# A change to a kernel

A Trainium2 kernel in raw Bass. Each change is traced through the code before it is run; then its result is given, and at the end why.

## The inputs

From the reference program:

~~~python
D_MODEL = 1024
BATCH = 1
SEQ = 1024
DEPTH = 2
GRID_W = 64
CTX_LEN = 256
HEAD_DIM = 64
ATT_WIDTH = D_MODEL // 2
ATT_HEADS = ATT_WIDTH // HEAD_DIM
LRU_WIDTH = D_MODEL // 2
LRU_BLOCKS = 8
LRU_BLOCK = LRU_WIDTH // LRU_BLOCKS
LRU_CONV = 4
LRU_PAD = (2, 1)
LRU_C = 8.0
IN_WIDTH_EVEN = 3 * ATT_WIDTH + 2 * LRU_WIDTH
WIN_ROWS_MAX = 8
WIN_COLS = 16
Q_ROWS = 2
SC_WIDTH = D_MODEL
SC_CONV = 3
SC_PAD = (1, 1)
FFN_HIDDEN = ((8 * D_MODEL + 3 * 256 - 1) // (3 * 256)) * 256
N_EVEN = (DEPTH + 1) // 2
N_ODD = DEPTH // 2
EPS = 1e-6
kernel_name = "hybrid_na_rglru_shortconv_dit"
_drawn_inputs = setup_inputs
def setup_inputs(seed: int = 0) -> dict:
    key = jax.random.key(seed)
    ks = iter(jax.random.split(key, 32))
    D = D_MODEL
    f32 = jnp.float32
    def nrm(shape, s):
        return s * jax.random.normal(next(ks), shape, f32)
    u = jax.random.uniform(next(ks), (N_EVEN, 2, LRU_WIDTH), f32, minval=0.9, maxval=0.999)
    p = u ** (1.0 / LRU_C)
    lam = jnp.log(p) - jnp.log1p(-p)
    return {
        "x": nrm((BATCH, SEQ, D), 1.0),
        "c": nrm((BATCH, D), 1.0),
        "ctx": nrm((BATCH, CTX_LEN, D), 1.0),
        "c_ctx": nrm((D,), 1.0),
        "mod_w": nrm((DEPTH, D, 6 * D), D ** -0.5),
        "mod_b": nrm((DEPTH, 6 * D), 0.02),
        "norm1_g": 1.0 + nrm((DEPTH, D), 0.05),
        "norm2_g": 1.0 + nrm((DEPTH, D), 0.05),
        "ffn_w_gu": nrm((DEPTH, D, 2 * FFN_HIDDEN), D ** -0.5),
        "ffn_w_down": nrm((DEPTH, FFN_HIDDEN, D), FFN_HIDDEN ** -0.5),
        "e_w_in": nrm((N_EVEN, D, IN_WIDTH_EVEN), D ** -0.5),
        "e_w_out": nrm((N_EVEN, ATT_WIDTH + LRU_WIDTH, D), (ATT_WIDTH + LRU_WIDTH) ** -0.5),
        "e_conv_w": nrm((N_EVEN, LRU_CONV, LRU_WIDTH), LRU_CONV ** -0.5),
        "e_conv_b": nrm((N_EVEN, LRU_WIDTH), 0.02),
        "e_lru_wr": nrm((N_EVEN, 2, LRU_BLOCKS, LRU_BLOCK, LRU_BLOCK), LRU_BLOCK ** -0.5),
        "e_lru_br": nrm((N_EVEN, 2, LRU_WIDTH), 0.02),
        "e_lru_wi": nrm((N_EVEN, 2, LRU_BLOCKS, LRU_BLOCK, LRU_BLOCK), LRU_BLOCK ** -0.5),
        "e_lru_bi": nrm((N_EVEN, 2, LRU_WIDTH), 0.02),
        "e_lru_lam": lam,
        "e_rpb": nrm((N_EVEN, ATT_HEADS, 2 * WIN_ROWS_MAX - 1, 2 * WIN_COLS - 1), 0.1),
        "o_w_in": nrm((N_ODD, D, 3 * SC_WIDTH), D ** -0.5),
        "o_conv_w": nrm((N_ODD, SC_CONV, SC_WIDTH), SC_CONV ** -0.5),
        "o_w_out": nrm((N_ODD, SC_WIDTH, D), SC_WIDTH ** -0.5),
        "final_g": 1.0 + nrm((D,), 0.05),
    }
def setup_inputs(seed=0):
    import zlib
    import numpy as np
    out = dict(_drawn_inputs(seed))
    spreads = {}
    factors = {'norm2_g': 2.744, 'e_lru_br': 8.0, 'e_lru_bi': 8.0, 'e_rpb': 8.0}
    for name, (base, spread) in spreads.items():
        noise = np.random.default_rng([zlib.crc32(name.encode()), seed]).standard_normal(out[name].shape)
        drawn = base * np.exp(spread * noise) if base else spread * noise
        out[name] = jnp.asarray(drawn.astype(out[name].dtype))
    for name, factor in factors.items():
        out[name] = (out[name] * factor).astype(out[name].dtype)
    return out
~~~

## The kernel

This version passes the check below. Parts that the changes do not touch are left out, as marked.

~~~python
from contextlib import ExitStack
import concourse.bass as bass
from concourse import mybir
ALU = mybir.AluOpType
ACT = mybir.ActivationFunctionType
AX_X = mybir.AxisListType.X
F32 = mybir.dt.float32
F32R = mybir.dt.float32r
P = 128
EPS = 1e-6
FAR = 1e30
GRID = 64
HALF = 512
UNIT = 1024
class Steps:
    def __init__(self, eng, sem):
        self.eng, self.sem, self.n, self.base = eng, sem, 0, 0
    def run(self, ins):
        ins.then_inc(self.sem, 1)
        self.n += 1
        self.eng.wait_ge(self.sem, self.base + self.n)
    def begin_loop(self, i, per):
        self.start, self.base, self.per = self.n, i * per, per
    def end_loop(self, rounds):
        assert self.n - self.start == self.per, (self.n - self.start, self.per)
        self.n, self.base = self.start + rounds * self.per, 0
def backbone(nc, t):
    x, context, out = t["x"], t["ctx"], t["out"]
    _, SEQ, D = x.shape
    CTX = context.shape[1]
    FT = D // P
    TT = SEQ // P
    CT = CTX // P
    KEYS = CTX + SEQ
    LT = t["e_conv_b"].shape[1] // P
# ... lines 36 to 42 left out
    with es:
        def sem(name):
            return es.enter_context(nc.semaphore(name))
        def keep(name, shape, dt=F32):
            return es.enter_context(nc.sbuf_tensor(name, shape, dt))
        def at(kb, name, shape, dt=F32):
            with ExitStack() as s:
                if kb:
                    s.enter_context(nc.sbuf_tensor("below_" + name, [P, int(kb * 256)], F32))
                return s.enter_context(nc.sbuf_tensor(name, shape, dt))
        h_spill = nc.dram_tensor("h_spill", (P, FT, SEQ), F32, kind="Internal").ap()
        q_spill = nc.dram_tensor("q_spill", (LT, P, SEQ), F32, kind="Internal").ap()
        k_spill = nc.dram_tensor("k_spill", (LT, P, KEYS), F32, kind="Internal").ap()
        v_spill = nc.dram_tensor("v_spill", (P, TT + CT, LT * P), F32, kind="Internal").ap()
# ... lines 57 to 74 left out
        mod_ring = at(0, "mod_ring", [P, 4, UNIT])
        mod_row = at(16, "mod_row", [2, 2, UNIT])
        act_lo = keep("act_lo", [P, FT, SEQ], F32R)
        w_hi4 = keep("w_hi4", [P, 4, UNIT], F32R)
        w_lo4 = keep("w_lo4", [P, 4, UNIT], F32R)
        raw = keep("raw", [P, 2, UNIT])
# ... lines 81 to 85 left out
        par = keep("par", [P, 124])
        cond = keep("cond", [P, FT, 2])
        gains = keep("gains", [P, 5, FT])
        half_b = keep("half_b", [P, 16])
        sp2 = keep("sp2", [P, 8])
        sp4 = keep("sp4", [P, 8])
# ... lines 92 to 97 left out
        w_hi2 = at(32, "w_hi2", [P, 2, UNIT], F32R)
        w_lo2 = at(40, "w_lo2", [P, 2, UNIT], F32R)
# ... lines 100 to 104 left out
        x_in = at(32, "x_in", [P, TT + CT, D])
# ... lines 106 to 113 left out
        mod_in_f = at(88, "mod_in_f", [P, 2, UNIT])
        mod_acc_f = at(60, "mod_acc_f", [P, UNIT])
# ... lines 116 to 119 left out
        z_f = at(88, "z_f", [P, 2, HALF])
        t_pad = at(92, "t_pad", [P, SEQ + 2])
        gain_diag = at(60, "gain_diag", [P, FT, P])
        fin_rows = at(88, "fin_rows", [P, 2, D])
        lru_r = at(0, "lru_r", [P, 2, KEYS])
# ... lines 125 to 135 stand in the diff
        ctx_lo = at(88, "ctx_lo", [P, FT, CTX], F32R)
        EDGE = 14 * GRID
        MID = 10 * GRID
        WIDE = MID + CTX
        assert WIDE == 896 and WIDE <= UNIT
        q_st = at(0, "q_st", [P, 2, SEQ], F32R)
        k_hi = at(8, "k_hi", [P, 2, KEYS], F32R)
        k_lo = at(18, "k_lo", [P, 2, KEYS], F32R)
# ... lines 144 to 147 left out
        v_hi = at(80.5, "v_hi", [P, 2, TT + CT, P], F32R)
        v_lo = at(90.5, "v_lo", [P, 2, TT + CT, P], F32R)
        k_raw0 = at(85.5, "k_raw0", [P, KEYS])
        q_raw0 = at(95.5, "q_raw0", [P, SEQ])
        bank = es.enter_context(nc.psum_tensor("bank", [P, 8, HALF], F32))
# ... lines 153 to 155 left out
        U_P = 0
        U_V = U_P + 4 * LT
        U_O = U_V + 4
# ... lines 159 to 162 left out
        s_par, s_ident, s_turn, s_par_t = sem("par_landed"), sem("ident_made"), sem("x_turned"), sem("par_turned")
        s_cond, s_param = sem("cond_ready"), sem("par_placed")
        s_x = [sem(f"x_landed{j}") for j in range(TT + CT)]
        s_xpa, s_xpd = sem("x_placed_by_act"), sem("x_placed_by_dve")
# ... lines 167 to 172 stand in the diff
        s_hi, s_split = sem("unit_hi"), sem("unit_split")
        s_sq, s_sum, s_ss, s_sqrt, s_rstd = sem("squared"), sem("summed"), sem("sumsq_in_psum"), sem("rms_ready"), sem("diag_ready")
        s_bc, s_scal, s_nhi, s_norm = sem("rstd_spread"), sem("scaled_ready"), sem("normed_hi"), sem("norm_done")
        s_spill, s_reload = sem("h_spilled"), [sem(f"h_reloaded{j}") for j in range(3)]
        s_proj, s_projev = sem("proj_done"), sem("proj_evacuated")
        s_qk = sem("qk_stored")
        s_pad, s_conv = sem("pads_zero"), sem("x_convolved")
        s_gw, s_gwz = sem("gate_w_landed"), sem("gate_w_zero")
        s_gate, s_gatev = sem("gate_done"), sem("gate_evacuated")
# ... lines 182 to 184 left out
        s_v, s_vev = sem("v_done"), sem("v_evacuated")
        s_ylh, s_yll = sem("lru_hi"), sem("lru_lo")
        s_rpb, s_zero = sem("rpb_padded"), sem("zero_row_ready")
        s_wide = sem("bias_widened")
# ... lines 189 to 195 stand in the diff
        s_pt = sem("probs_turned")
        s_pth, s_ptl = sem("turned_hi"), sem("turned_lo")
        s_pv, s_yf, s_yh, s_yl = sem("pv_done"), sem("y_scaled"), sem("y_hi"), sem("y_lo")
        s_out, s_hup = sem("out_done"), sem("h_updated")
# ... lines 200 to 208 left out
        def alone(eng):
            eng.sem_inc(s_alone, 1)
# ... lines 211 to 220 left out
        PAR = dict(n1=0, n2=16, nf=32, conv_w=40, conv_b=56, br=60, bi=68, lam=76, short_w=84, c=108)
        def window(b):
            lo = [min(max(r - 4, 0), SEQ // GRID - 8) for r in (2 * b, 2 * b + 1)]
            return lo[0] * GRID, lo[0] != lo[1]
        V_TILES = TT + CT
        V_ORDER = list(range(TT, V_TILES)) + list(range(TT))
# ... lines 227 to 229 left out
        def slots(b):
            first, count = window(b)[0] // P, 4 + window(b)[1]
            labels = [c if b < 4 else TT - 1 - c for c in range(first, first + count)]
            return {0 if n == LABELS - 1 else n: r for r, n in enumerate(labels)}
        def spans(half):
# ... lines 235 to 239 left out
            return out_[:3] + [(5 + x, TT + x, 0, 4) for x in range(CT)] + out_[3:]
# ... lines 241 to 260 left out
        def _(sp):
            w_in, w_out = t["e_w_in"][0], t["e_w_out"][0]
            AW = LT * P
            def load_unit(u, parity, src):
                if not isinstance(u, int) or u >= 2:
                    sp.wait_ge(s_split, u - 1)
                    if not isinstance(u, int):
                        alone(sp)
                dst = raw[:, parity, :]
                if len(src.shape) == 3:
                    dst = dst.rearrange("p (k m) -> p k m", k=src.shape[1])
                sp.dma_start(dst, src).then_inc(s_raw[parity], 16)
            def column_unit(w, col):
                return w[:, bass.ds(col, P)].rearrange("(k p) m -> p k m", p=P)
# ... lines 275 to 290 left out
            order_p = (3 * AW, 0, AW, 4 * AW)
            for j in range(2):
                load_unit(j, j, column_unit(w_in, order_p[j]))
# ... lines 294 to 297 left out
            for j in range(2, 4):
                load_unit(j, j % 2, column_unit(w_in, order_p[j]))
            mod_w = t["mod_w"].rearrange("l (k p) (w n) -> l w k p n", p=P, n=UNIT)
            for c in range(2):
                for k in range(FT):
                    sp.wait_ge(s_modmm, c * FT + k + 1)
                    sp.dma_start(mod_ring[:, k % 4, :], mod_w[0, c, k]).then_inc(s_mod[k % 4], 16)
            def load_mod(ring, layer, which, n, k):
                sp.wait_ge(s_macc, 8 * n + (k + 1))
                if not isinstance(n, int):
                    alone(sp)
                sp.dma_start(ring[:, k % 2, :], mod_w[layer, bass.ds(which, 1), k].rearrange("a p n -> p (a n)")).then_inc(s_mu[k % 2], 16)
            for head in range(HEADS):
                src = bass.AP(tensor=rpb_pad.tensor, offset=PAD + head * NR * NC + NC // 2, ap=[[NC, NR], [-1, GRID], [1, GRID]])
# ... lines 312 to 314 left out
            def load_gates(i):
                for d in range(2):
                    for g, w in enumerate((t["e_lru_wr"], t["e_lru_wi"])):
                        for a in range(2):
# ... lines 319 to 339 stand in the diff
                    sp.dma_start(bias_t[64 * a:64 * a + 64, head % 2, 0:EDGE].rearrange("p (j c) -> p j c", c=GRID),
                                 rpb_wide[head, 1 - a:15 - a].rearrange("j c k -> c j k")).then_inc(s_braw, 16)
            def load_head(head):
                pair, hh = divmod(head, 2)
                k_to, q_to = (k_raw0, q_raw0) if head < 2 else (k_raw, q_raw)
                for a in range(2):
                    half = slice(64 * a, 64 * a + 64)
                    sp.dma_start(k_to[half, :], k_spill[pair, 64 * hh:64 * hh + 64, :]).then_inc(s_hraw, 16)
                    sp.dma_start(q_to[half, :], q_spill[pair, 64 * hh:64 * hh + 64, :]).then_inc(s_hraw, 16)
            def load_values(pair):
                sp.dma_start(v_raw[:], v_spill[:, :, pair * P:(pair + 1) * P]).then_inc(s_vraw, 16)
            for j in range(2):
                load_unit(U_O + j, j % 2, column_unit(w_out, j * P))
            sp.wait_ge(s_wide, 16 * HEADS)
            sp.wait_ge(s_qk, 16 + 80 * LT)
            sp.wait_ge(s_rfree, 1 + LT)
            sp.wait_ge(s_v, CT)
            load_head(0)
# ... lines 358 to 364 stand in the diff
            load_bias(1)
            for j in range(LT):
                sp.dma_start(r_f[:, j, :], r_spill[j]).then_inc(s_rin, 16)
            for head in range(2, HEADS):
                if head % 2 == 0:
                    sp.wait_ge(s_vp, head // 2)
# ... lines 371 to 381 left out
            for j in range(2, 2 * FT):
                load_unit(U_O + j, j % 2, column_unit(w_out, (j % FT) * P))
            def ffn_loads(layer, u0, i, mod=None):
                gu, down = t["ffn_w_gu"][layer], t["ffn_w_down"][layer]
                for j, off in enumerate((0, HID, P, HID + P)):
                    load_unit(6 * i + (u0 + j), j % 2, column_unit(gu, i * (2 * P) + off))
                    if mod is not None:
                        for k in (2 * j, 2 * j + 1):
                            load_mod(mod_in_f, 1, mod, mod + LT, k)
                for j in range(2):
                    load_unit(6 * i + (u0 + 4 + j), j % 2, down[bass.ds(i * (2 * P) + j * P, P), :])
            ffn_loads(0, U_F0, 0)
            with sp.Fori(1, 1 + MODS) as i:
                ffn_loads(0, U_F0, i, i - 1)
            with sp.Fori(1 + MODS, ROUNDS) as i:
                ffn_loads(0, U_F0, i)
            with sp.Fori(0, FT // 2) as i:
                for j, off in enumerate((D, 2 * D, 0, D + P, 2 * D + P, P)):
                    load_unit(8 * i + (U_S + j), j % 2, column_unit(t["o_w_in"][0], i * (2 * P) + off))
                for j in range(2):
                    load_unit(8 * i + (U_S + 6 + j), j % 2, t["o_w_out"][0][bass.ds(i * (2 * P) + j * P, P), :])
            with sp.Fori(0, ROUNDS) as i:
# ... lines 404 to 411 left out
        def _(pool):
            steps = Steps(pool, s_bstep)
            steps.run(nc.gpsimd.memset(ident[:], 0.0))
# ... lines 415 to 422 left out
            def split(u, slot, parity, free=None):
# ... lines 424 to 427 left out
                nc.gpsimd.tensor_tensor(w_hi, raw[:, parity, :], ones[:, 0:1].to_broadcast([P, UNIT]),
                                        ALU.mult).then_inc(s_hi, 1)
                pool.wait_ge(s_hi, u + 1)
                nc.gpsimd.tensor_tensor(w_lo, raw[:, parity, :], w_hi, ALU.subtract).then_inc(s_split, 1)
# ... lines 432 to 441 left out
            for lo, w in ((0, 2), (CTX + 2, 3), (KEYS + 5, 1)):
                nc.gpsimd.memset(x_pad[:, lo:lo + w], 0.0).then_inc(s_pad, 1)
# ... lines 444 to 472 left out
            def split_head(head):
# ... lines 474 to 478 left out
                high(k_hi[:, slot, :], k_from[:], KEYS).then_inc(s_hstep, 1)
# ... lines 480 to 485 left out
            def split_values(pair):
                slot = pair % 2
                pool.wait_ge(s_vraw, 16 * (pair + 1))
                if pair >= 2:
                    pool.wait_ge(s_pv, 4 * (pair - 1))
                src, hi, lo = (a.rearrange("p t c -> p (t c)") for a in (v_raw[:, :, :], v_hi[:, slot], v_lo[:, slot]))
                steps.run(high(hi, src, KEYS))
                nc.gpsimd.tensor_tensor(lo, src, hi, ALU.subtract).then_inc(s_vp, 1)
# ... lines 494 to 529 left out
        def _(pe):
# ... lines 531 to 553 left out
            def mod_totals(n, acc):
                pe.wait_ge(s_macc, 8 * n + 10)
                for m in range(FT):
                    mm = pe.matmul(bank[:, 7, m:m + 1], acc[:, m * P:(m + 1) * P], ones[:, 0:1], start=True, stop=True)
                mm.then_inc(s_mfin, 1)
            def out_groups(n0, group, norm=None, mod=None):
                for idx in range(16):
# ... lines 561 to 563 left out
                    if mod is not None and idx == 12:
                        mod_totals(mod, mod_acc_f)
# ... lines 566 to 572 left out
            pe.sem_inc(s_mfin, 1)
# ... lines 574 to 578 left out
            for tt in range(TT + CT):
# ... lines 580 to 589 left out
            pe.wait_ge(s_xpa, TT + CT)
            pe.wait_ge(s_xpd, TT + CT)
            between = {8: (norm_sum, 0), 10: (norm_spread, 0), 11: (norm_sum, 1), 13: (norm_spread, 1), 14: (norm_sum, 2)}
            for u in range(2 * FT):
                c, k = divmod(u, FT)
                pe.wait_ge(s_mod[k % 4], c * 32 + 16 * (k // 4 + 1))
                for a in range(2):
                    mm = pe.matmul(bank[0:2, 2 * c + a, :], cond[:, k, :], mod_ring[:, k % 4, a * HALF:(a + 1) * HALF],
# ... lines 598 to 612 left out
            def project_in(i):
                for g, (unit, part) in enumerate(GROUPS):
                    if part == 0:
                        pe.wait_ge(s_split, 4 * i + unit + 1)
                    pe.wait_ge(s_projev, 10 * i + g + 1)
                    if part == 2:
                        mm = columns(bank[:, g % 5, 0:CTX], unit, ctx_hi, ctx_lo, slice(0, CTX), N_CTX)
# ... lines 620 to 656 stand in the diff
                k0, wide = window(b)
                if b == 0:
                    pe.wait_ge(s_hd, hd + 1)
                if s >= 2:
                    pe.wait_ge(s_min, s - 1)
# ... lines 662 to 666 left out
                for dst, src, n in parts:
                    out_ = bank_f[:, o + dst:o + dst + n]
# ... lines 669 to 671 left out
            def turn_probs(s):
                p, w, of = probs[s % 3], width(s), slots(s % TT)
# ... lines 674 to 676 left out
                for n in range(4):
                    mm = pe.transpose(bank[:, 4, n * P:(n + 1) * P], p[:, of[n] * P:(of[n] + 1) * P], ident[:])
# ... lines 679 to 681 left out
                if 4 in of:
                    pe.transpose(bank[:, 5, 0:P], p[:, of[4] * P:(of[4] + 1) * P], ident[:])
                for x in range(CT):
# ... lines 685 to 694 left out
            def values(g, part):
                slot, buf, every = g // 4 % 2, g % 2, spans(g % 2)
                if part == 0:
                    pe.wait_ge(s_ptl, 8 * g + 8)
                    if g % 4 == 0:
                        pe.wait_ge(s_vp, g // 4 + 1)
# ... lines 701 to 718 left out
            def project_out(half, m, dst):
                slot = (half * FT + m) % 4
                pe.wait_ge(s_split, U_O + half * FT + m + 1)
# ... lines 722 to 731 left out
            def ffn_round(layer, i, u0, norm_in, norm_out=None, mod=None, first=False):
                q0 = 4 * ROUNDS * layer
                for q in range(4):
                    half, tile = divmod(q, 2)
                    pe.wait_ge(s_hidf, 4 * i + (q0 + q + 1))
                    for a in range(2):
                        if half == 0:
                            pe.wait_ge(s_split, 6 * i + (u0 + 2 * tile + a + 1))
# ... lines 740 to 743 left out
                def down(half, m, dst):
                    if m == 0:
                        pe.wait_ge(s_split, 6 * i + (u0 + 6))
# ... lines 747 to 760 left out
            def short_round(i, norm_out=None, first=False):
                for tile in range(2):
                    n = 4 * i + 2 * tile
                    for g, (unit, half) in enumerate(((0, 0), (1, 0), (0, 1), (1, 1), (2, 0), (2, 1))):
                        if half == 0:
                            pe.wait_ge(s_split, 8 * i + (U_S + 3 * tile + unit + 1))
# ... lines 767 to 776 left out
                def down(half, m, dst):
                    if m == 0:
                        pe.wait_ge(s_split, 8 * i + (U_S + 8))
# ... lines 780 to 816 left out
        def _(act):
# ... lines 818 to 824 left out
            def rms(n):
                act.wait_ge(s_ss, n + 1)
                nc.scalar.activation(std[:, 0, 0:NORMS[n][2] // P], bank[:, 7, 0:NORMS[n][2] // P], ACT.Sqrt,
                                     bias=eps_t[:, 0:1], scale=1.0 / D).then_inc(s_sqrt, 1)
            def modulate(n, f):
# ... lines 830 to 834 left out
                nc.scalar.activation(normed[:, f % 2, 0:w], scaled[:, f % 2, 0:w], ACT.Identity, bias=b, scale=g)
                dst = (ctx_hi if n == N_CTX else act_hi)[:, f, cols(n)]
                nc.scalar.activation(dst, scaled[:, f % 2, 0:w], ACT.Identity, bias=b, scale=g).then_inc(s_nhi, 1)
# ... lines 838 to 853 left out
            act.sem_inc(s_gatev, 3)
            act.sem_inc(s_qk, 16)
            for tt in range(TT + CT):
# ... lines 857 to 861 left out
            for j in range(2):
                nc.scalar.activation(cond[:, :, j], par[:, PAR["c"] + j * FT:PAR["c"] + (j + 1) * FT], ACT.Silu).then_inc(s_cond, 1)
            for tt in range(TT + CT):
                dst = h[:, 0:4, tt * P:(tt + 1) * P] if tt < TT else ctx_t[:, 0:4, (tt - TT) * P:(tt - TT + 1) * P]
                act.wait_ge(s_turn, 2 * tt + 1)
                nc.scalar.copy(dst, bank[:, 2 * (tt % 2), :].rearrange("p (f c) -> p f c", c=P)).then_inc(s_xpa, 1)
            act.wait_ge(s_xpa, TT + CT)
            act.wait_ge(s_xpd, TT + CT)
            act.wait_ge(s_const, 1)
            nc.scalar.activation(sp_t[:, 1, :], sp_t[:, 0, :], ACT.Exp, scale=-1.0).then_inc(s_act, 1)
# ... lines 872 to 876 left out
            for c in range(2):
                act.wait_ge(s_modmm, 4 + FT * (c + 1))
                for a in range(2):
                    nc.scalar.copy(mod_row[:, c, a * HALF:(a + 1) * HALF], bank[0:2, 2 * c + a, :]).then_inc(s_modrow, 1)
            act.dma_start(h_spill, h[:, :, :]).then_inc(s_spill, 16)
            act.wait_ge(s_const, 2)
            for n in (0, 1, 2):
                for f in range(FT):
                    modulate(n, f)
# ... lines 886 to 892 stand in the diff
                for g, (unit, part) in enumerate(GROUPS[:8]):
                    out_of(g)
                    w = CTX if part == 2 else HALF
                    if unit == 0:
                        dst = 2 if part == 2 else CTX + 5 + part * HALF
                        nc.scalar.copy(x_pad[:, dst:dst + w], bank[:, g % 5, 0:w]).then_inc(s_projev, 1)
                        continue
                    if g == 1:
                        act.wait_ge(s_qk, 80 * i + 16)
                    o = 2 * (unit - 1) + part
# ... lines 903 to 912 stand in the diff
                    nc.scalar.activation(g_gelu[:, (g - 8) * HALF:(g - 7) * HALF], bank[:, g % 5, :],
# ... lines 914 to 943 stand in the diff
                nc.scalar.activation(probs[s % 3][:, 0:w], probs[s % 3][:, 0:w], ACT.Exp, bias=low_all[:, s:s + 1], scale=-1.0,
                                     accum_out=sums[:, s:s + 1]).then_inc(s_exp, 1)
            def turned_high(s):
# ... lines 947 to 953 stand in the diff
                nc.scalar.copy(pt[:, 0:4, :], bank[:, 4, :].rearrange("p (c n) -> p c n", n=P)).then_inc(s_pth, 1)
                act.wait_ge(s_pt, 2 * s + 2)
                nc.scalar.copy(pt[:, lo:7, :], bank[:, 5, (lo - 4) * P:3 * P].rearrange("p (c n) -> p c n", n=P)).then_inc(s_pth, 1)
            def inverse_rows(g):
# ... lines 958 to 961 left out
                nc.scalar.copy(inv_rows[rows, :], bank[rows, 7, :]).then_inc(s_invr, 1)
            def y_high(g):
                act.wait_ge(s_yf, g + 1)
                nc.scalar.copy(act_hi[block_of(g)], y_f[block_of(g)]).then_inc(s_yh, 1)
# ... lines 966 to 976 left out
            def ffn_round(layer, i):
                q0 = 4 * ROUNDS * layer
                for q in range(4):
# ... lines 980 to 984 left out
                    nc.scalar.copy(hid_hi[:, tile, half * HALF:(half + 1) * HALF], hid_f[:, q % 2, :]).then_inc(s_hidh, 1)
            with act.Fori(0, ROUNDS - 1) as i:
# ... lines 987 to 990 left out
            def short_round(i):
                for tile in range(2):
                    n = 4 * i + 2 * tile
                    for half in range(2):
                        act.wait_ge(s_sg, 12 * i + (6 * tile + 2 * half + 1))
                        nc.scalar.copy(cg_sb[:, half, :], bank[:, 2 * half, :]).then_inc(s_cg, 1)
                    for half in range(2):
                        act.wait_ge(s_zf, n + half + 3)
                        nc.scalar.copy(z_hi[:, tile, half * HALF:(half + 1) * HALF], z_f[:, half, :]).then_inc(s_zh, 1)
            with act.Fori(0, FT // 2 - 1) as i:
# ... lines 1001 to 1003 left out
            with act.Fori(0, ROUNDS - 1) as i:
# ... lines 1005 to 1007 left out
            for tt in range(TT):
# ... lines 1009 to 1012 left out
                nc.scalar.activation(fin_rows[:, tt % 2, 0:HALF], bank[:, 2 * (tt % 2), :], ACT.Copy,
                                     scale=fin_scale[:, tt:tt + 1]).then_inc(s_fra, 1)
        @block.vector
        def _(dve):
            steps = Steps(dve, s_dve)
            V = nc.vector
            def add_squares(n, f):
# ... lines 1020 to 1025 left out
                else:
                    dve.wait_ge(s_sum, 8 * n + f)
                    V.tensor_tensor(sumsq[:, 0:w], sumsq[:, 0:w], sq[:, f % 2, 0:w], ALU.add).then_inc(s_sum, 1)
            def inverse_rms(n):
# ... lines 1030 to 1036 left out
                steps.run(V.reciprocal(std[:, 1, 0:w], std[:, 0, 0:w]))
                for j in range(w):
                    last = V.tensor_scalar(diag[:, j, :], ident[:], std[:, 1, j:j + 1], None, ALU.mult)
                last.then_inc(s_rstd, 1)
            def scale(n, f):
# ... lines 1042 to 1045 left out
                V.tensor_tensor(scaled[:, f % 2, 0:w], src[:, f, cols(n)], bank[:, SPREAD[n], 0:w], ALU.mult).then_inc(s_scal, 1)
# ... lines 1047 to 1051 left out
            def apply_norm(n, between=lambda f: None):
                scale(n, 0)
                scale(n, 1)
                for f in range(FT):
                    low(n, f)
                    if f + 2 < FT:
                        scale(n, f + 2)
                    between(f)
            def update(n0, idx, gate):
                half, m = divmod(idx, FT)
                dve.wait_ge(s_out, n0 + idx + 1)
                dst = h[:, m, half * HALF:(half + 1) * HALF]
                V.scalar_tensor_tensor(out=dst, in0=bank[:, 4 + m % 2, :], scalar=mods[:, gate, m:m + 1], in1=dst,
                                       op0=ALU.mult, op1=ALU.add).then_inc(s_hup, 1)
            def mod_unit(n, k, ring, acc):
                dve.wait_ge(s_mu[k % 2], 64 * n + 16 * (k // 2 + 1))
                if k == 0:
                    dve.wait_ge(s_mfin, n + 1)
                    ins = V.tensor_scalar(acc[:], ring[:, 0, :], cond[:, 0, 0:1], None, ALU.mult)
                else:
                    dve.wait_ge(s_macc, 8 * n + (k + 2))
                    ins = V.scalar_tensor_tensor(out=acc[:], in0=ring[:, k % 2, :], scalar=cond[:, k, 0:1], in1=acc[:],
                                                 op0=ALU.mult, op1=ALU.add)
                ins.then_inc(s_macc, 1)
            def mod_set(n, row):
                dve.wait_ge(s_mfin, n + 2)
                V.tensor_tensor(mods[:, bass.ds(row, 1), :].rearrange("p a f -> p (a f)"), bank[:, 7, 0:FT],
                                mod_bias[:, bass.ds(row, 1), :].rearrange("p a f -> p (a f)"), ALU.add).then_inc(s_mset, 1)
            def set_gains(*sets):
                for k, src, which, g in sets:
                    last = V.scalar_tensor_tensor(out=gains[:, k, :], in0=src[:, which, :], scalar=1.0, in1=par[:, g:g + FT],
                                                  op0=ALU.add, op1=ALU.mult)
# ... lines 1084 to 1111 left out
            for s, credits in ((s_conv, 1), (s_lru, 1), (s_macc, 2), (s_hup, 2),
# ... lines 1113 to 1115 left out
            V.tensor_copy(par[:], bank[:, 0, 0:124]).then_inc(s_param, 1)
            V.tensor_copy(mod_bias[:, :, :].rearrange("p a f -> p (a f)"), bank[:, 0, 128:224]).then_inc(s_param, 1)
            for tt in range(TT + CT):
                dst = h[:, 4:8, tt * P:(tt + 1) * P] if tt < TT else ctx_t[:, 4:8, (tt - TT) * P:(tt - TT + 1) * P]
                dve.wait_ge(s_turn, 2 * tt + 2)
                V.tensor_copy(dst, bank[:, 2 * (tt % 2) + 1, :].rearrange("p (f c) -> p f c", c=P)).then_inc(s_xpd, 1)
            dve.wait_ge(s_param, 2)
            lam = par[:, PAR["lam"]:PAR["lam"] + 8]
            steps.run(V.tensor_scalar(sp_t[:, 2, :], lam, -1.0, None, ALU.mult))
            V.tensor_tensor(sp_t[:, 0, :], sp_t[:, 2, :], lam, ALU.max).then_inc(s_const, 1)
            steps.run(V.tensor_scalar(half_b[:], par[:, PAR["br"]:PAR["br"] + 16], 0.5, None, ALU.mult))
# ... lines 1127 to 1130 left out
            for c in range(2):
                dve.wait_ge(s_modt, c + 1)
                summed = bank[:, 4, 2 * c * FT:2 * (c + 1) * FT].rearrange("p (m j) -> p m j", j=2)
                for j, dst in enumerate((mods, mods_ctx)):
                    V.tensor_tensor(dst[:, c, :], summed[:, :, j], mod_bias[:, c, :], ALU.add).then_inc(s_modset, 1)
            dve.wait_ge(s_modset, 2 * 2)
            set_gains((0, mods, SC1, PAR["n1"]), (1, mods_ctx, SC1, PAR["n1"]))
# ... lines 1138 to 1141 left out
            steps.run(V.tensor_scalar(y2, e, 2.0, None, ALU.add))
            steps.run(V.reciprocal(y, y2))
            steps.run(V.tensor_tensor(y, e, y, ALU.mult))
            steps.run(V.tensor_tensor(y2, y, y, ALU.mult))
            steps.run(V.tensor_scalar(acc, y2, 1.0 / 17, 1.0 / 15, ALU.mult, ALU.add))
            for k in (13, 11, 9, 7, 5, 3, 1):
                steps.run(V.tensor_tensor(acc, acc, y2, ALU.mult))
                steps.run(V.tensor_scalar(acc, acc, 1.0 / k, None, ALU.add))
            steps.run(V.tensor_tensor(acc, acc, y, ALU.mult))
            steps.run(V.tensor_scalar(sp_t[:, 2, :], sp_t[:, 2, :], 0.0, 2.0, ALU.max, ALU.mult))
            steps.run(V.scalar_tensor_tensor(out=sp2[:], in0=acc, scalar=4.0, in1=sp_t[:, 2, :], op0=ALU.mult, op1=ALU.add))
# ... lines 1153 to 1176 stand in the diff
                    if d == 0:
                        steps.run(V.tensor_tensor_scan(Q, R, I, 0.0, ALU.mult, ALU.add))
                    else:
# ... lines 1180 to 1201 stand in the diff
            def logits(s):
                hd, b = divmod(s, TT)
                k0, wide = window(b)
                w = width(s)
                o = 2 * (s % 2) * HALF
                at0 = EDGE if wide else (k0 - 2 * b * GRID) + 6 * GRID
# ... lines 1208 to 1212 left out
                steps.run(V.tensor_tensor_reduce(out=probs[s % 3][:, w:w + CTX], in0=bank_f[:, o + w:o + w + CTX],
                                                 in1=zero[:, 0:1].to_broadcast([P, CTX]), scale=1.0, scalar=FAR, op0=ALU.add,
                                                 op1=ALU.min, accum_out=low_ctx[:, s:s + 1]))
                V.tensor_tensor_reduce(out=probs[s % 3][:, 0:w], in0=bank_f[:, o:o + w], in1=bias_t[:, hd % 2, at0:at0 + w],
                                       scale=1.0, scalar=low_ctx[:, s:s + 1], op0=ALU.add, op1=ALU.min,
# ... lines 1218 to 1221 left out
            def turned_low(s):
                g, i = divmod(s, 4)
                lo = 4 if window(s % TT)[1] else 5
                for n, (part, src) in enumerate(((slice(0, 4), bank[:, 4, :]), (slice(lo, 7), bank[:, 5, (lo - 4) * P:3 * P]))):
# ... lines 1226 to 1228 left out
            def y_scaled(g):
# ... lines 1230 to 1232 left out
                V.tensor_tensor(y_f[rows, pair, sl], bank[rows, 6, :], inv_rows[rows, :], ALU.mult).then_inc(s_yf, 1)
# ... lines 1234 to 1248 left out
            def hidden(layer, i, mod=None):
                q0 = 4 * ROUNDS * layer
                for q in range(4):
# ... lines 1252 to 1254 left out
                    V.tensor_tensor(hid_f[:, q % 2, :], silu_g[:, q % 2, :], bank[:, 2 * tile + 1, :], ALU.mult).then_inc(s_hidf, 1)
# ... lines 1256 to 1277 left out
            dve.wait_ge(s_mset, LT + MODS)
            set_gains((3, mods, MODS + SC1, PAR["n1"] + FT), (4, mods, MODS + SC2, PAR["n2"] + FT))
            ffn(0, N_S)
            for lo in (0, SEQ + 1):
                V.memset(t_pad[:, lo:lo + 1], 0.0).then_inc(s_tz, 1)
            dve.wait_ge(s_tz, 2)
            def short(i):
                for tile in range(2):
                    n, g = 4 * i + 2 * tile, 12 * i + 6 * tile
                    for half in range(2):
                        dve.wait_ge(s_cg, n + half + 1)
                        dve.wait_ge(s_sg, g + (2 * half + 2))
                        V.tensor_tensor(t_pad[:, 1 + half * HALF:1 + (half + 1) * HALF], cg_sb[:, half, :],
                                        bank[:, 2 * half + 1, :], ALU.mult).then_inc(s_t, 1)
# ... lines 1292 to 1299 left out
                    for half in range(2):
                        sl = slice(half * HALF, (half + 1) * HALF)
                        dve.wait_ge(s_sg, g + (5 + half))
                        V.tensor_tensor(z_f[:, half, :], conv_t[:, sl], bank[:, half, :], ALU.mult).then_inc(s_zf, 1)
# ... lines 1304 to 1319 left out
            for tt in range(TT):
# ... lines 1321 to 1323 left out
                V.tensor_scalar(fin_rows[:, tt % 2, HALF:D], bank[:, 2 * (tt % 2) + 1, :], fin_scale[:, tt:tt + 1], None,
                                ALU.mult).then_inc(s_frd, 1)
# ... lines 1326 to 1342 left out
~~~

## The check

Each version is built for the chip and then run in the instruction-level simulator with its race detector on. The run must end, and the outputs must be finite and agree with the reference within bounds. A version can fail by a data race, a semaphore race, a deadlock, NaN or inf, wrong values, a read of memory that it has not written, or a refusal by the build. The simulator fills memory that was never written with NaN and refuses most reads of bytes that still belong to an earlier tile.

## Change 1, to the kernel above

~~~diff
--- before.py
+++ after.py
@@ -125,11 +125,11 @@
         lru_i = at(10, "lru_i", [P, 2, KEYS])
         lru_q = at(20, "lru_q", [P, 2, KEYS])
         gate_w = at(30, "gate_w", [P, 4, P])
-        mod_in_p = at(32, "mod_in_p", [P, 2, UNIT])
+        mod_in_p = [at(kb, f"mod_in_p{j}", [P, UNIT]) for j, kb in enumerate((32, 36, 58, 62))]
         mod_acc_p = at(44, "mod_acc_p", [P, UNIT])
         g_gelu = at(40, "g_gelu", [P, SEQ])
         qk_out = at(48, "qk_out", [P, 5, HALF])
-        v_tok = at(48, "v_tok", [P, TT + CT, LT * P])
+        v_tok = at(48, "v_tok", [P, 5, LT * P])
         x_pad = at(68, "x_pad", [P, KEYS + 6])
         x_conv = at(73.5, "x_conv", [P, KEYS])
         ctx_hi = at(80, "ctx_hi", [P, FT, CTX], F32R)
@@ -167,6 +167,7 @@
         s_mod = [sem(f"mod_landed{j}") for j in range(4)]
         s_modmm, s_modrow, s_modt, s_modset = sem("mod_summed"), sem("mod_row_ready"), sem("mod_turned"), sem("mod_set")
         s_mu = (sem("mod_unit_landed0"), sem("mod_unit_landed1"))
+        s_mp = [sem(f"mod_part_landed{j}") for j in range(4)]
         s_macc, s_mfin, s_mset = sem("mod_unit_added"), sem("mod_totals_ready"), sem("mod_vector_set")
         s_const = sem("constants_ready")
         s_raw = (sem("raw_landed0"), sem("raw_landed1"))
@@ -189,7 +190,7 @@
         s_braw = sem("bias_landed")
         s_bias = sem("bias_built")
         s_bstep = sem("pool_step")
-        s_vst, s_vraw, s_vp = sem("v_stored"), sem("v_landed"), sem("v_split")
+        s_vst, s_vraw, s_vp = [sem(f"v_stored{j}") for j in range(5)], sem("v_landed"), sem("v_split")
         s_hraw, s_hd, s_hstep = sem("qk_landed"), sem("qk_split"), sem("qk_hi")
         s_sc, s_min, s_exp = sem("scores_done"), sem("min_ready"), sem("probs_ready")
         s_inv, s_spread, s_invr = sem("inverse_sums_ready"), sem("inverse_spread"), sem("inverse_rows_ready")
@@ -319,21 +320,36 @@
                             sp.dma_start(gate_w[64 * a:64 * a + 64, 2 * d + g, 64 * a:64 * a + 64],
                                          w[0, d, bass.ds(2 * i + a, 1)].rearrange("a p n -> p (a n)")).then_inc(s_gw, 16)
             def load_mod_p(n, k):
-                load_mod(mod_in_p, 0, n + 2, n, k)
+                if n or k >= 4:
+                    sp.wait_ge(s_macc, 8 * n + k - 1)
+                sp.dma_start(mod_in_p[k % 4][:], mod_w[0, n + 2, k]).then_inc(s_mp[k % 4], 16)
             sp.wait_ge(s_gwz, 1)
             load_gates(0)
-            with sp.Fori(1, LT) as i:
-                for j in range(4):
-                    load_unit(4 * i + j, j % 2, column_unit(w_in, i * P + order_p[j]))
-                    for k in (2 * j, 2 * j + 1):
+            for k in range(4):
+                load_mod_p(0, k)
+            for i in range(1, LT):
+                for j in range(2):
+                    load_unit(4 * i + j, j, column_unit(w_in, i * P + order_p[j]))
+                if i >= 2:
+                    for k in range(4, FT):
+                        load_mod_p(i - 2, k)
+                load_unit(4 * i + 2, 0, column_unit(w_in, i * P + order_p[2]))
+                if i >= 2:
+                    for k in range(4):
                         load_mod_p(i - 1, k)
+                load_unit(4 * i + 3, 1, column_unit(w_in, i * P + order_p[3]))
                 sp.wait_ge(s_gate, i * 12)
-                alone(sp)
                 load_gates(i)
             wv = w_in.rearrange("(k p) n -> p k n", p=P)
             for j in range(4):
                 load_unit(U_V + j, j % 2, wv[:, 2 * j:2 * j + 2, 2 * AW:3 * AW])
-            for k in range(FT):
+                if j == 1:
+                    for k in range(4, FT):
+                        load_mod_p(LT - 2, k)
+                if j == 2:
+                    for k in range(4):
+                        load_mod_p(LT - 1, k)
+            for k in range(4, FT):
                 load_mod_p(LT - 1, k)
             def load_bias(head):
                 for a in range(2):
@@ -358,7 +374,8 @@
             load_bias(0)
             sp.wait_ge(s_hd, 1)
             load_head(1)
-            sp.wait_ge(s_vst, 16 * (TT + CT))
+            for j in range(5):
+                sp.wait_ge(s_vst[j], 16 * V_TILES // 5)
             sp.wait_ge(s_v, V_TILES)
             load_values(0)
             sp.wait_ge(s_bias, 1)
@@ -620,37 +637,39 @@
                     else:
                         mm = columns(bank[:, g % 5, :], unit, act_hi, act_lo, slice(part * HALF, (part + 1) * HALF), part)
                     mm.then_inc(s_proj, 1)
+                    if i and g == 6:
+                        pe.wait_ge(s_gatev, 12 * i + 3)
+                        mod_totals(i - 1, mod_acc_p)
             def gates(i):
                 pe.wait_ge(s_conv, i + 2)
                 pe.wait_ge(s_gw, i * 128 + 128)
+                if i:
+                    pe.wait_ge(s_mset, i)
                 for g in range(12):
                     lo = (g % 3) * HALF
                     w = min(HALF, KEYS - lo)
                     pe.wait_ge(s_gatev, 12 * i + g + 1)
                     pe.matmul(bank[:, 5 + g % 3, 0:w], gate_w[:, g // 3, :], x_conv[:, lo:lo + w],
                               start=True, stop=True).then_inc(s_gate, 1)
-            project_in(0)
-            gates(0)
-            with pe.Fori(1, LT) as i:
+            for i in range(LT):
                 project_in(i)
-                pe.wait_ge(s_gatev, 12 * i + 3)
-                mod_totals(i - 1, mod_acc_p)
-                pe.wait_ge(s_mset, i)
                 gates(i)
             pe.wait_ge(s_projev, 5 + 10 * LT)
-            pe.wait_ge(s_split, U_V + 4)
             for n, tt in enumerate(V_ORDER):
                 if n >= 4:
                     pe.wait_ge(s_vev, n - 3)
                 a_hi, a_lo, c0 = (act_hi, act_lo, tt * P) if tt < TT else (ctx_hi, ctx_lo, (tt - TT) * P)
                 for k in range(FT):
+                    if n == 0 and k % 2 == 0:
+                        pe.wait_ge(s_split, U_V + k // 2 + 1)
                     w_hi, w_lo = w_slot(k // 2)
                     sl = slice((k % 2) * HALF, (k % 2 + 1) * HALF)
                     mm = product(bank[:, n % 4, :], (a_hi[:, k, c0:c0 + P], a_lo[:, k, c0:c0 + P]),
                                  w_hi[:, sl], w_lo[:, sl], k == 0, k == FT - 1)
                 mm.then_inc(s_v, 1)
-            pe.wait_ge(s_gatev, 3 + 12 * LT)
-            mod_totals(LT - 1, mod_acc_p)
+                if n == V_TILES - 3:
+                    pe.wait_ge(s_gatev, 3 + 12 * LT)
+                    mod_totals(LT - 1, mod_acc_p)
             pe.wait_ge(s_vev, V_TILES)
             def scores(s):
                 hd, b = divmod(s, TT)
@@ -886,7 +905,7 @@
             act.wait_ge(s_spill, 16)
             act.wait_ge(s_norm, 8 * (N_CTX + 1))
             act.wait_ge(s_const, 3)
-            with act.Fori(0, LT) as i:
+            for i in range(LT):
                 def out_of(g):
                     act.wait_ge(s_proj, 10 * i + g + 1)
                 act.wait_ge(s_conv, i + 1)
@@ -903,10 +922,9 @@
                     nc.scalar.activation(qk_out[:, o, 0:w], bank[:, g % 5, 0:w], ACT.Copy,
                                          scale=-(64 ** -0.5) if unit == 1 else 1.0).then_inc(s_projev, 1)
                     act.wait_ge(s_projev, 10 * i + (5 + g + 1))
-                    alone(act)
                     at0 = 0 if part == 2 else (CTX if unit == 2 else 0) + part * HALF
-                    dst = (q_spill if unit == 1 else k_spill)[bass.ds(i, 1), :, at0:at0 + w]
-                    act.dma_start(dst.rearrange("a p n -> p (a n)"), qk_out[:, o, 0:w]).then_inc(s_qk, 16)
+                    dst = (q_spill if unit == 1 else k_spill)[i, :, at0:at0 + w]
+                    act.dma_start(dst, qk_out[:, o, 0:w]).then_inc(s_qk, 16)
                 act.wait_ge(s_lru, i + 1)
                 for g in (8, 9):
                     out_of(g)
@@ -914,30 +932,29 @@
                                          ACT.Gelu_apprx_tanh).then_inc(s_projev, 1)
                 for g in range(12):
                     m, lo = g // 3, (g % 3) * HALF
-                    w = min(HALF, KEYS - lo)
+                    w, of = min(HALF, KEYS - lo), i + (m % 2 * 8 + m // 2 * LT)
                     act.wait_ge(s_gate, 12 * i + g + 1)
-                    alone(act)
                     nc.scalar.activation((lru_i if m % 2 else lru_r)[:, m // 2, lo:lo + w], bank[:, 5 + g % 3, 0:w], ACT.Tanh,
-                                         bias=half_b[:, bass.ds(i + (m % 2 * 8 + m // 2 * LT), 1)], scale=0.5).then_inc(s_gatev, 1)
+                                         bias=half_b[:, of:of + 1], scale=0.5).then_inc(s_gatev, 1)
                 act.wait_ge(s_gatev, 12 * i + 15)
                 act.wait_ge(s_rfree, i + 1)
-                alone(act)
                 for d in range(2):
-                    sp = sp2[:, bass.ds(i + d * LT, 1)]
+                    sp = sp2[:, i + d * LT:i + d * LT + 1]
                     nc.scalar.activation(lru_q[:, d, :], lru_r[:, d, :], ACT.Tanh, bias=sp, scale=sp).then_inc(s_s, 1)
                 for d in range(2):
-                    sp = sp4[:, bass.ds(i + d * LT, 1)]
+                    sp = sp4[:, i + d * LT:i + d * LT + 1]
                     nc.scalar.activation(lru_r[:, d, :], lru_r[:, d, :], ACT.Exp, bias=sp, scale=sp).then_inc(s_s, 1)
                 act.wait_ge(s_s, 4 * i + 4)
-                alone(act)
                 for d in range(2):
                     nc.scalar.activation(lru_q[:, d, :], lru_q[:, d, :], ACT.Sqrt).then_inc(s_rs, 1)
             act.wait_ge(s_qk, 16 + 80 * LT)
             for n, tt in enumerate(V_ORDER):
                 act.wait_ge(s_v, n + 1)
-                nc.scalar.copy(v_tok[:, tt, :], bank[:, n % 4, :]).then_inc(s_vev, 1)
+                if n >= 5:
+                    act.wait_ge(s_vst[n % 5], 16 * (n // 5))
+                nc.scalar.copy(v_tok[:, n % 5, :], bank[:, n % 4, :]).then_inc(s_vev, 1)
                 act.wait_ge(s_vev, n + 1)
-                act.dma_start(v_spill[:, tt, :], v_tok[:, tt, :]).then_inc(s_vst, 16)
+                act.dma_start(v_spill[:, tt, :], v_tok[:, n % 5, :]).then_inc(s_vst[n % 5], 16)
             def exps(s):
                 w = width(s) + CTX
                 act.wait_ge(s_min, s + 1)
@@ -947,7 +964,8 @@
                 g, i = divmod(s, 4)
                 pt, lo = pt_hi[g % 2][:, i], 4 if window(s % TT)[1] else 5
                 if s == 4:
-                    act.wait_ge(s_vst, 16 * (TT + CT))
+                    for j in range(5):
+                        act.wait_ge(s_vst[j], 16 * V_TILES // 5)
                 if i == 0 and g >= 2:
                     act.wait_ge(s_pv, g - 1)
                 act.wait_ge(s_pt, 2 * s + 1)
@@ -1153,24 +1171,39 @@
             V.tensor_scalar(sp4[:], sp2[:], -2.0, None, ALU.mult).then_inc(s_const, 1)
             def convolve(i):
                 dve.wait_ge(s_projev, 10 * i + 10)
+                if i:
+                    dve.wait_ge(s_gate, 12 * i)
                 for j in range(4):
-                    w = par[:, bass.ds(i + (PAR["conv_w"] + j * LT), 1)]
+                    c = i + (PAR["conv_w"] + j * LT)
+                    w, b = par[:, c:c + 1], par[:, i + PAR["conv_b"]:i + PAR["conv_b"] + 1]
                     for part, (src, dst, n) in enumerate(((0, 0, CTX), (CTX + 3, CTX, SEQ))):
                         win, xc = x_pad[:, src + j:src + j + n], x_conv[:, dst:dst + n]
                         if j == 0:
-                            ins = V.tensor_scalar(xc, win, w, par[:, bass.ds(i + PAR["conv_b"], 1)], ALU.mult, ALU.add)
+                            ins = V.tensor_scalar(xc, win, w, b, ALU.mult, ALU.add)
                         else:
                             ins = V.scalar_tensor_tensor(out=xc, in0=win, scalar=w, in1=xc, op0=ALU.mult, op1=ALU.add)
                         if part:
                             ins.then_inc(s_conv, 1) if j == 3 else steps.run(ins)
+            def mod_part(n, k):
+                dve.wait_ge(s_mp[k % 4], 32 * n + 16 * (k // 4 + 1))
+                if k == 0:
+                    dve.wait_ge(s_mfin, n + 1)
+                    ins = V.tensor_scalar(mod_acc_p[:], mod_in_p[0][:], cond[:, 0, 0:1], None, ALU.mult)
+                else:
+                    dve.wait_ge(s_macc, 8 * n + (k + 2))
+                    ins = V.scalar_tensor_tensor(out=mod_acc_p[:], in0=mod_in_p[k % 4][:], scalar=cond[:, k, 0:1],
+                                                 in1=mod_acc_p[:], op0=ALU.mult, op1=ALU.add)
+                ins.then_inc(s_macc, 1)
             def recur(i):
-                for k in range(2):
-                    mod_unit(i, k, mod_in_p, mod_acc_p)
+                for d in range(2):
+                    dve.wait_ge(s_gatev, 12 * i + (3 + 6 * (d + 1)))
+                    dve.wait_ge(s_conv, i + 2)
+                    steps.run(V.scalar_tensor_tensor(out=lru_i[:, d, :], in0=lru_i[:, d, :], scalar=1.0, in1=x_conv[:],
+                                                     op0=ALU.add, op1=ALU.mult))
+                for k in range(4):
+                    mod_part(i, k)
                 for d in range(2):
                     R, I, Q = lru_r[:, d, :], lru_i[:, d, :], lru_q[:, d, :]
-                    dve.wait_ge(s_gatev, 12 * i + (3 + 6 * (d + 1)))
-                    dve.wait_ge(s_conv, i + 2)
-                    V.scalar_tensor_tensor(out=I, in0=I, scalar=1.0, in1=x_conv[:], op0=ALU.add, op1=ALU.mult)
                     dve.wait_ge(s_rs, 2 * i + d + 1)
                     steps.run(V.scalar_tensor_tensor(out=Q, in0=R, scalar=1.0, in1=Q, op0=ALU.add, op1=ALU.mult))
                     steps.run(V.tensor_tensor(I, I, Q, ALU.mult))
@@ -1180,22 +1213,19 @@
                         rev, lat = slice(CTX - 1, None, -1), slice(KEYS - 1, CTX - 1, -1)
                         steps.run(V.tensor_tensor_scan(Q[:, rev], R[:, rev], I[:, rev], 0.0, ALU.mult, ALU.add))
                         steps.run(V.tensor_tensor_scan(Q[:, lat], R[:, lat], I[:, lat], Q[:, 0:1], ALU.mult, ALU.add))
-                    for k in range(3 * d + 2, 3 * d + 5):
-                        mod_unit(i, k, mod_in_p, mod_acc_p)
                 steps.run(V.tensor_tensor(lru_i[:, 0, 0:SEQ], lru_q[:, 0, CTX:], lru_q[:, 1, CTX:], ALU.add))
                 dve.wait_ge(s_projev, 10 * i + 15)
                 V.scalar_tensor_tensor(out=lru_q[:, 0, 0:SEQ], in0=lru_i[:, 0, 0:SEQ], scalar=0.5, in1=g_gelu[:],
                                        op0=ALU.mult, op1=ALU.mult).then_inc(s_lru, 1)
+                for k in range(4, FT):
+                    mod_part(i, k)
             dve.wait_ge(s_pad, 3)
             convolve(0)
-            recur(0)
-            with dve.Fori(1, LT) as i:
-                steps.begin_loop(i - 1, 11)
-                convolve(i)
-                mod_set(i - 1, i + 1)
+            for i in range(LT):
                 recur(i)
-            steps.end_loop(LT - 1)
-            mod_set(LT - 1, LT + 1)
+                if i + 1 < LT:
+                    convolve(i + 1)
+                mod_set(i, i + 2)
             dve.wait_ge(s_mset, LT)
             set_gains((2, mods, SC2, PAR["n2"]))
             dve.wait_ge(s_v, V_TILES)
~~~

### Trace

1. Hunks, in order.
   - Layout: `mod_in_p` goes from one tile at 32-40 KB to four 4 KB tiles at 32, 36, 58 and 62. `v_tok` shrinks from 20 KB to 10 KB at 48.
   - Semaphores: `s_mp` (four) is new, and `s_vst` becomes five.
   - SP: `load_mod_p` is rewritten with its own DMA on `s_mp[k % 4]`. The loop is unrolled, and the loads are spread among the units.
   - SP: there are five waits on `s_vst`.
   - PE: `mod_totals` moves after group 6, and `s_mset` is waited in `gates`. The `s_split` waits of the V units are split up, and the last totals move into the V loop (bank 7).
   - ACT: the loop is unrolled with static slices. `v_tok` becomes a ring of five, and `turned_high` waits on five semaphores.
   - DVE: `mod_part` is new, and `recur` and `convolve` are reordered and unrolled.

2. Space. `at(kb, ...)` places a tile kb KB above the current base.
   - The `mod_in_p` tiles cover 32-36, 36-40, 58-62 and 62-66.
   - `g_gelu` is 40-44, `mod_acc_p` 44-48, `qk_out` 48-58 (5 x 2 KB), and `x_pad` starts at 68. None of these overlap.
   - The new `v_tok` is 48-58. It meets only `qk_out`, and ACT waits `s_qk, 16 + 80 * LT` before the first V copy.
   - `x_in` (32-72) is read by PE before the mod matmuls. SP's last `s_modmm` wait is 16; with the start credit of 4, that means 12 increments, of two matmuls each, past those reads. That closes it for `x_in`. The norm temporaries' addresses are left out, so nothing is claimed about them at 58-66.

3. `load_mod_p` counts. `s_macc` starts with 2 credits. Load (n,k) overwrites the slot used by (n,k-4), whose completion brings `s_macc` to 8n+k-4+1+2 = 8n+k-1. The wait is `8 * n + k - 1`, so it matches. For n=0, k=4 it waits 3, which is one add done. `mod_part` waits `32 * n + 16 * (k // 4 + 1)`; each slot gets two loads per n, so (1,0) needs 48 and gets 16+16+16. No two loads of one slot are in flight together, as a per-slot DMA semaphore requires.

4. Does SP deadlock against the LRU phase?
   - i=1: units 4 to 7, then `s_gate` 12, then gates(1).
   - i=2: units 8 and 9 need `s_split` 7 and 8 (units 6 and 7). Then loads (0,4..7) wait `s_macc` 3..6, which `mod_part(0,0..3)` supplies.
   - PE in `project_in(1)`, after g=6, needs `s_macc` 10, met by `mod_part(0,7)`. `s_gatev` 15 is 3 credits + 12, so bank 7 is drained.
   - `convolve(1)` needs `s_projev` 20 = 5+10+5, groups 0-4, which come before that pause. `mod_set(0,2)` then lifts `s_mset` to 1 for `gates(1)`.
   - Loads (1,0..3) follow unit 10, whose wait is `s_split` 9. The old code also needed `s_split` 9 and 10 before `recur(1)` could finish, so this dependency is weaker.
   - Last: (2,4..7) come after unit 17, (3,0..3) after unit 18 and (3,4..7) after unit 19. PE totals(3) at n=7 needs `s_macc` 34, which all eight adds of n=3 provide. No cycle here.

5. DVE reuse. `lru_i` is now combined before the mod adds. It waits `s_gatev` 12i+9 and 12i+15, which cover groups 3-5 and 9-11. `convolve(i+1)` overwrites `x_conv`; `dve.wait_ge(s_gate, 12 * i)` covers PE's reads, and `steps.run` covers DVE's own. ACT's next `lru_i` write follows `act.wait_ge(s_lru, i + 1)`. The added operands are slices of SBUF tensors, so nothing new in legality.

6. V ring. n=5 waits `s_vst[0]` 16. At the end each slot has 2 x 16 = 32, and `16 * V_TILES // 5` is 32. PE fills each V unit's wait at k = 0, 2, 4, 6 as 17..20. Bank 7 for totals(3) waits `s_gatev` 51. These close.

7. Is attention now exposed to late mod adds? Adds k=4..7 moved after `s_lru`, so `s_rfree` no longer implies that they are done. `load_values(0)` follows `s_v` 10, and PE's totals(3) at n=7 precedes that, so it is ordered after all adds. `bias_t`'s address is left out, so an overlap between Pool's bias building and `mod_in_p[0]` cannot be settled. It remains only a possible race.

8. Which counts did the removed block feed? The old `load_mod_p` called `load_mod`, which does `.then_inc(s_mu[k % 2], 16)`. Each set put 4 x 16 = 64 on each `s_mu`, so four sets (LT = 512/128 = 4) put 256 there. The new loads raise only `s_mp`. Who still waits on `s_mu`?
   - `mod_unit` is unchanged: `dve.wait_ge(s_mu[k % 2], 64 * n + 16 * (k // 2 + 1))`.
   - SP in the FFN still calls `load_mod(mod_in_f, 1, mod, mod + LT, k)`, so n starts at 4.

9. Could DVE's FFN call use an n that restarts at 0? That call is in left-out, unchanged lines. The same n enters `s_macc, 8 * n + (k + 2)` and `s_mfin, n + 1`, which are cumulative over the LRU sets. `load_mod` waits `s_macc, 8 * n + (k + 1)` with n = mod + LT. `dve.wait_ge(s_mset, LT + MODS)` also counts the LRU sets with the FFN ones. In the passing code `s_mu` stood at 256 when the FFN began, and n=4 gave 272 for k=0, exactly one more load. So n=4 is the consistent value.

10. Values in the new version at the first FFN mod set:
   - `s_macc` is 2+32 = 34. SP's load k=0 waits 33 and k=1 waits 34, so both issue. `s_mu[0]` becomes 16 and `s_mu[1]` becomes 16.
   - SP's k=2 waits `s_macc` 35, which needs the first FFN add.
   - DVE's `mod_unit(4, 0, ...)` waits `s_mu[0]` 272 while it holds 16.
   - SP waits on DVE and DVE waits on a count that only SP raises. A start credit in a left-out line does not help: it is unchanged, and any such credit would have shifted the passing count equally, leaving this one 256 short.
   - SP stops loading weight units, so Pool stops, and DVE raises `s_hidf` no further, so PE and ACT stop as well.

11. Weighing. The LRU and V phases trace cleanly where printed. Possible overlaps at 58-66 and with `bias_t` depend on unseen addresses and would be met earlier if real. The certain fault is the `s_mu` count, short by 256 on each semaphore. The first FFN mod add should wait for ever, on every schedule. The forecast is a hang in the layer 0 FFN.

Verdict before the run: it deadlocks (chance of passing: 4 in 100).

### Result

The version deadlocked.

~~~text
DeadlockException: Deadlock detected!
simulate(): machine quiescent with 6 timeline(s) still parked — deadlock:
  Core 0: SP waits for DVE, DVE waits for SP.
  The program has branches, so an instruction said to be still to come may never run.
  Core 0: SP is stuck at I-435 (EventSemaphore, just before kernel.py:310): mod_unit_added (Sem132) is 34 and must be >= 35. DVE I-13306 (TensorScalarPtr, kernel.py:1088) would add 1, but comes 1 instruction after I-13304, where DVE is stuck; 7 more instructions would add to it.
  Core 0: DVE is stuck at I-13304 (RegisterAlu, just before kernel.py:1088): mod_unit_landed0 (Sem126) is 16 and must be >= 272. SP I-413 (DMACopy, kernel.py:310) adds 16 on each pass of its loop, and SP is stuck in that loop at I-435; 3 more instructions would add to it.
  Core 0: PL is stuck at I-1366 (RegisterAlu, just before kernel.py:445): raw_landed0 (Sem136) is 352 and must be >= 368. SP I-396 (DMACopy, kernel.py:273) adds 16 on each pass of its loop, and SP is stuck in that loop at I-435; 12 more instructions would add to it.
  Core 0: PE is stuck at I-5793 (EventSemaphore, just before kernel.py:550): hidden_ready (Sem205) is 3 and must be >= 4. DVE I-13293 (TensorTensor, kernel.py:1285) adds 1 on each pass of its loop, and DVE is stuck in that loop at I-13304; 19 more instructions would add to it.
  Core 0: ACT is stuck at I-11347 (TensorCopy, kernel.py:1003): hidden_ready (Sem205) is 3 and must be >= 4. DVE I-13293 (TensorTensor, kernel.py:1285) adds 1 on each pass of its loop, and DVE is stuck in that loop at I-13304; 19 more instructions would add to it.
~~~

## Trying a fix

Steps 8 and 10 found it: mod_unit_landed0 is 16 where DVE needs 272, and SP waits for mod_unit_added 35 at 34. The `s_mu` target in `mod_unit` must drop the 64 * LT of sets now counted on `s_mp`. The cumulative `s_macc` and `s_mfin` targets must stay.

~~~diff
--- before.py
+++ after.py
@@ -1083,5 +1083,5 @@
                                        op0=ALU.mult, op1=ALU.add).then_inc(s_hup, 1)
             def mod_unit(n, k, ring, acc):
-                dve.wait_ge(s_mu[k % 2], 64 * n + 16 * (k // 2 + 1))
+                dve.wait_ge(s_mu[k % 2], 64 * (n - LT) + 16 * (k // 2 + 1))
                 if k == 0:
                     dve.wait_ge(s_mfin, n + 1)
~~~

With n = 4 the targets for k = 0, 2, 4, 6 become 16, 32, 48, 64, which are the four loads per semaphore in each set. SP issues k = 2 after the add of k = 0, so each load follows the wait before it and none is counted early. The space is unchanged. The risks are a left-out wait that still uses the old `s_mu` total, and a fault after the first FFN set that the hang hid. The LRU and V phases have already run, so passing is likely. Chance of passing: 88 in 100.

The patched version passed the check.

The run confirms the new `s_mu` target and shows no second fault; the patched version was not run on a chip. The patch cures the fault: each wait again counts its own FFN loads. It adds no order and gives up no part of the change. A start credit of 256 on each `s_mu` would also end the hang, but it would stand for loads that no longer raise it.

## Why change 1 failed

The rule that decides the case is the code's own arithmetic: a wait must be reachable from increments that still exist, and an absolute target also counts the increments of earlier phases. Before the change the LRU sets raised `s_mu` too, and that protected the line in `mod_unit`. A chip would hang too, since the Trainium skill lists an unsatisfiable set of semaphore waits as a cause of hangs (not run).

The trace in hindsight. The forecast was right, by the real cause. Steps 8 to 10 decided it.

Step 4 is false in "so this dependency is weaker". Old loads (1,0..3) needed `s_split` up to 8 and now need 9. The old last load of set 1 needed 10, while (1,4..7) now follow unit 13, which needs 12. The dependency is stronger, though the run got past it.

Step 2 is too narrow in "It meets only `qk_out`": `x_in` at 32-72 also covers 48-58. Its reads are long past by then, so nothing follows from it.

Step 9 inferred n=4 on DVE from left-out calls, and the message's target for DVE confirms it. The doubts in step 7 and on 58-66 rested on unseen addresses. The failing run reached the FFN without a race report, and the patched version keeps that layout and passed the check.

To carry over. When a change takes some of a semaphore's increments away, for example by moving a shared helper's DMA loads to new semaphores, recount every absolute wait on the old semaphore that remains, including those in later phases whose index starts at an offset such as `mod + LT`.
